# A change to a kernel

A Trainium2 kernel in Tile. Each change is traced through the code before it is run; then its result is given, and at the end why.

## The inputs

From the reference program:

~~~python
D_MODEL = 2048
BATCH = 1
SEQ = 512
DEPTH = 1
CHUNK = 64
N_META = 16
HEAD_DIM = 128
D_ATTN = D_MODEL // 2
ATTN_HEADS = D_ATTN // HEAD_DIM
POOL_WINDOWS = (2, 4, 8, 16)
N_POOL_GROUPS = len(POOL_WINDOWS)
D_POOL = D_MODEL // 2
POOL_GROUP_DIM = D_POOL // N_POOL_GROUPS
D_FF = 11 * D_MODEL // 4
CONV_WIDTH = 3
Q_BLOCK = 128
EPS = 1e-6
SPLIT_SIZES = (D_ATTN, D_ATTN, D_ATTN, ATTN_HEADS, D_POOL, D_MODEL, D_MODEL)
SPLIT_IDX = tuple(int(i) for i in np.cumsum(SPLIT_SIZES)[:-1])
D_IN = sum(SPLIT_SIZES)
F_OFF = 3 * D_ATTN
kernel_name = 'hybrid_fox_pool_convffn'
_drawn_inputs = setup_inputs
def setup_inputs(seed: int = 0) -> dict:
    key = jax.random.key(seed)
    ks = jax.random.split(key, 18)
    f32 = jnp.float32
    nrm = lambda k, shape, s: jax.random.normal(k, shape, f32) * s
    gain = lambda k, n: jnp.ones((DEPTH, n), f32) + nrm(k, (DEPTH, n), 0.02)
    b_in = nrm(ks[4], (DEPTH, D_IN), 0.02)
    f_bias = jax.random.uniform(ks[5], (DEPTH, ATTN_HEADS), f32, 1.0, 5.0)
    b_in = b_in.at[:, F_OFF:F_OFF + ATTN_HEADS].add(f_bias)
    return {
        'x': nrm(ks[0], (BATCH, SEQ, D_MODEL), 1.0),
        'meta_tokens': nrm(ks[1], (N_META, D_MODEL), 1.0),
        'mix_pre_g': gain(ks[2], D_MODEL),
        'w_in': nrm(ks[3], (DEPTH, D_MODEL, D_IN), D_MODEL ** -0.5),
        'b_in': b_in,
        'w_attn_o': nrm(ks[6], (DEPTH, D_ATTN, D_MODEL), D_ATTN ** -0.5),
        'pool_w': nrm(ks[7], (DEPTH, N_POOL_GROUPS, POOL_GROUP_DIM, POOL_GROUP_DIM), POOL_GROUP_DIM ** -0.5),
        'pool_scale': jnp.ones((DEPTH, D_POOL), f32) + nrm(ks[8], (DEPTH, D_POOL), 0.1),
        'w_pool_o': nrm(ks[9], (DEPTH, D_POOL, D_MODEL), D_POOL ** -0.5),
        'w_out': nrm(ks[10], (DEPTH, D_MODEL, D_MODEL), D_MODEL ** -0.5),
        'mix_post_g': gain(ks[11], D_MODEL),
        'ffn_pre_g': gain(ks[12], D_MODEL),
        'w_ffn_up': nrm(ks[13], (DEPTH, D_MODEL, 2 * D_FF), D_MODEL ** -0.5),
        'ffn_conv_w': nrm(ks[14], (DEPTH, CONV_WIDTH, 2 * D_FF), CONV_WIDTH ** -0.5),
        'ffn_conv_b': nrm(ks[15], (DEPTH, 2 * D_FF), 0.02),
        'w_ffn_down': nrm(ks[16], (DEPTH, D_FF, D_MODEL), D_FF ** -0.5),
        'ffn_post_g': gain(ks[17], D_MODEL),
    }
def setup_inputs(seed=0):
    import zlib
    import numpy as np
    out = dict(_drawn_inputs(seed))
    spreads = {}
    factors = {'mix_pre_g': 2.981,
     'mix_post_g': 3.519,
     'ffn_pre_g': 3.493,
     'ffn_conv_b': 3.475,
     'ffn_post_g': 4.884}
    for name, (base, spread) in spreads.items():
        noise = np.random.default_rng([zlib.crc32(name.encode()), seed]).standard_normal(out[name].shape)
        drawn = base * np.exp(spread * noise) if base else spread * noise
        out[name] = __import__('jax').numpy.asarray(drawn.astype(out[name].dtype))
    for name, factor in factors.items():
        out[name] = (out[name] * factor).astype(out[name].dtype)
    return out
~~~

## The kernel

This version passes the check below. Parts that the changes do not touch are left out, as marked.

~~~python
from contextlib import ExitStack
import concourse.bass as bass
import concourse.tile as tile
from concourse import mybir
from concourse._compat import with_exitstack
F32 = mybir.dt.float32
F32R = mybir.dt.float32r
AF = mybir.ActivationFunctionType
OP = mybir.AluOpType
AX = mybir.AxisListType
PSUM = bass.MemoryType.PSUM
DRAM = bass.MemoryType.DRAM
RAW, HI, LO = 6, 4, 4
LOOK = 3
NOUT = 6
P = 128
D = 2048
KT = D // P
META = 16
SEQ = 512
L = META + SEQ
T0 = META - 2
NT = L - T0
NA = 258
# ... lines 25 to 38 stand in the diff
C_G = [64, 80, 96, 112]
C_W = 128
C_B = C_W + 3 * 88
C_PS = C_B + 88
C_BF = C_PS + 8
C_N = C_BF + 1
def f32(ap):
    return ap.bitcast(F32)
@with_exitstack
def block(ctx, tc, xT, win, wf, wao, wpw, wpo, wout, wup, wdn, consts, out):
    nc = tc.nc
    ctx.enter_context(tc.manual_schedule())
    act, dve, pool, pe = nc.scalar, nc.vector, nc.gpsimd, nc.tensor
    cp = ctx.enter_context(tc.tile_pool(name="const", bufs=1))
    fp = ctx.enter_context(tc.tile_pool(name="act", bufs=NF))
# ... lines 54 to 97 stand in the diff
        "out": lambda m: wout[m], "up": lambda m: wup[m], "dn": lambda g, m: wdn[g, m],
    }
    loads, units, base = [], [], []
    for key in order:
# ... lines 102 to 109 stand in the diff
                units.append(("", len(loads)))
                loads.append((srcs[key[0]](*key[1:]), c))
    raws, sources, ready, sums = {}, {}, {}, {}
    at = {"load": 0, "sum": 0, "hi": 0, "lo": 0, "use": 0, "live": 0}
    NU = len(units)
    NL = len(loads)
    def load_next():
        n = at["load"]
        if n < NL:
            src, c = loads[n]
            raw = wp.tile([P, 1024], F32, name="wraw", tag="wraw", bufs=RAW)
            nc.sync.dma_start(raw, src[:, c:c + 1024])
            raws[n] = raw
# ... lines 123 to 143 left out
                    sums[name] = wp.tile([P, 1024], F32, name="wsum", tag="wsum", bufs=2)
# ... lines 145 to 160 left out
    def make_lo():
# ... lines 162 to 164 left out
        lo = wp.tile([P, 1024], F32R, name="wlo", tag="wlo", bufs=LO)
        dve.tensor_tensor(lo, sources.pop(i), f32(ready[i][0]), op=OP.subtract)
        ready[i].append(lo)
        kind, n = units[i]
        last = {"": 0, "S3": 2, "S4": 1, "22": 3}.get(kind)
# ... lines 170 to 179 left out
    def weights(*key, ahead=1):
        n = at["use"]
        assert order[n] == key, (order[n], key)
        at["use"] += 1
        u = base[n]
        prepare(u + (LOOK if ahead else 1), ahead)
        if ahead:
            load_ahead()
        def w(t):
            if t >= 8 and ahead:
                prepare(u + 1 + LOOK)
                load_ahead()
            c = P * (t % 8)
# ... lines 193 to 201 stand in the diff
            prepare(u + i + 1 + LOOK, 0, 1)
            load_ahead()
            hi, lo = ready[u + i]
            return lambda k: (hi[:, P * k:P * (k + 1)], lo[:, P * k:P * (k + 1)])
        return unit
    def last_weights(i):
        at["quarter"] = at.get("quarter", 2 * NL - 16)
        while at["quarter"] < min(2 * NL, 2 * NL - 16 + i + 5):
            q = at["quarter"]
            raw = raw_of(q // 2)[:, 512 * (q % 2):512 * (q % 2 + 1)]
            hi, lo = F("dh", F32R, 512), F("dl", F32R, 512)
            split(raw, hi, lo)
            last_w.append((hi, lo))
# ... lines 215 to 220 left out
    class Side:
        def __init__(self):
            self.gens, self.wait = [], 0.0
        def add(self, gen):
            self.gens.append(gen)
        def tick(self, us):
            if self.gens:
                self.wait -= us
            while self.gens and self.wait <= 0:
                try:
                    self.wait += next(self.gens[0])
                except StopIteration:
                    self.gens.pop(0)
        def finish(self):
            while self.gens:
                self.wait = 0.0
                self.tick(0.0)
    side, side2 = Side(), Side()
    def split(src, hi, lo):
        act.copy(hi, src)
        dve.tensor_tensor(lo, src, f32(hi), op=OP.subtract)
    def mm3(parts, nk, w, x, more=False):
        us = sum(3 * (xs.stop - xs.start) / 2330.0 for _, xs in parts)
        for k in range(nk):
            wh, wl = w(k)
            xh, xl = x(k)
            for j, (a, b) in enumerate(((wh, xh), (wh, xl), (wl, xh))):
                for po, xs in parts:
                    pe.matmul(po, a, b[:, xs], start=k == 0 and j == 0 and not more,
                              stop=k == nk - 1 and j == 2, skip_group_check=more)
            side.tick(us)
            side2.tick(us)
    ones = cp.tile([P, P], F32, name="ones")
# ... lines 254 to 270 stand in the diff
        dve.scalar_tensor_tensor(s, s, -0.5, dst, op0=OP.mult, op1=OP.mult)
        dve.scalar_tensor_tensor(dst, s, 1.5, dst, op0=OP.add, op1=OP.mult)
    FULL = [(slice(248, 512), slice(0, 264)), (slice(512, 776), slice(264, 528))]
    TAIL = [(slice(254, 512), slice(T0, HB)), (slice(512, 768), slice(HB, L))]
    wfr = cp.tile([P, KT * H + KT], F32, name="wfr")
    xr = [F("xr") for _ in range(KT)]
    nc.sync.dma_start(wfr, wf)
    for k in range(KT):
        nc.sync.dma_start(xr[k], xT[k])
# ... lines 280 to 283 left out
    warm = sp.tile([P, 1], F32, name="warm", bufs=1)
    dve.memset(warm, 0.0)
    act.activation(warm, warm, AF.Identity)
    wf_s2 = [wp.tile([P, 8, P], F32R, name="wf_s", tag="wlo", bufs=LO) for _ in range(2)]
    wfr3 = wfr[:, :KT * H].rearrange("p (k m) -> p k m", m=H)
    dve.memset(f32(wf_s2[0]), 0.0)
    pool.memset(f32(wf_s2[1]), 0.0)
    def split_f(t):
# ... lines 292 to 313 stand in the diff
        if k < 2:
            act.activation(xacc[k], xr[k], AF.Square)
        else:
            sq[k] = F("sq")
            if k % 2:
                pool.tensor_tensor(sq[k], xr[k], xr[k], op=OP.mult)
            else:
# ... lines 321 to 339 stand in the diff
    ccol2 = cp.tile([2, H], F32, name="ccol2")
    cmeta = cp.tile([2, H, META], F32, name="cmeta")
# ... lines 342 to 367 stand in the diff
            dve.tensor_copy(nxt[:, :sh], cur[:, :sh])
# ... lines 369 to 378 stand in the diff
        dve.tensor_copy(ccol, pc[:, :32].rearrange("p (i h) -> p i h", h=H))
# ... lines 380 to 422 stand in the diff
        return crow
# ... lines 424 to 435 stand in the diff
        pv = s_ps("pv")
        for j in range(4):
            pe.transpose(pv[:, P * j:P * (j + 1)], vT[:, META + P * j:META + P * (j + 1)], ident)
        split(pv, vh, vl)
        pvm = s_ps("pvm")
        pe.transpose(pvm[:META, :P], vT[:, :META], ident)
        split(pvm[:META, :P], vmh, vml)
        yield 2.0
        p2 = s_ps("p2")
        for j, (a, b) in enumerate(((qh, kh), (qh, kl), (ql, kh))):
            pe.matmul(p2[:, :256], a[:, T0:T0 + P], b[:, :256], start=j == 0, stop=j == 2)
        dve.tensor_copy(s2[:, h, :], p2[:2, :META])
        yield 1.5
        probs = [None] * 4
        for i in (3, 2, 1, 0):
# ... lines 451 to 455 left out
            if i < 3:
                ps = s_ps("ps")
                parts = [(ps[:, :max(nk, 256)], slice(0, max(nk, 256)))]
                pss = ps[:, :nk]
            else:
                ps = mm_ps("ps3")
                parts = [(ps[:, po], xs) for po, xs in FULL]
                pss = ps[:, 248:776]
# ... lines 464 to 479 left out
        for j in (3, 2, 1, 0):
# ... lines 481 to 483 left out
            hi, lo = F("pth", F32R, SEQ), F("ptl", F32R, SEQ)
# ... lines 485 to 487 left out
            split(pt[:, P * j:512], hi[:, P * j:], lo[:, P * j:])
            pth[j], ptl[j] = hi, lo
            yield 1.4
        pm = s_ps("pm")
        for i in range(4):
            pe.transpose(pm[:META, P * i:P * (i + 1)], probs[i][0][:, :META], ident)
        mh, ml = F("pth", F32R, SEQ), F("ptl", F32R, SEQ)
        split(pm[:META], mh[:META], ml[:META])
        yield 3.0
        pa = s_ps("pa")
        steps = [(vmh, vml, mh[:META], ml[:META], 0)]
        for j in range(4):
            c = slice(P * j, P * (j + 1))
            steps.append((vh[:, c], vl[:, c], pth[j], ptl[j], min(P * j, 256)))
# ... lines 502 to 508 stand in the diff
        d2 = cp.tile([2, H, META], F32, name="d2")
        dve.tensor_tensor(d2, ccol2.unsqueeze(2).to_broadcast([2, H, META]), cmeta, op=OP.subtract)
        dve.scalar_tensor_tensor(s2, s2, SCALE, d2, op0=OP.mult, op1=OP.add)
        pool.affine_select(s2, s2, [[0, H], [-1, META]], OP.is_ge, NEG, base=T0, channel_multiplier=1)
        m2 = cp.tile([2, H], F32, name="m2")
        z2 = cp.tile([2, H], F32, name="z2")
        dve.reduce_max(m2, s2, axis=AX.X)
        dve.tensor_tensor(s2, s2, m2.unsqueeze(2).to_broadcast([2, H, META]), op=OP.subtract)
        act.activation(s2, s2, AF.Exp)
        dve.reduce_sum(z2, s2, axis=AX.X)
        dve.reciprocal(z2, z2)
        dve.tensor_tensor(s2, s2, z2.unsqueeze(2).to_broadcast([2, H, META]), op=OP.mult)
        mask = cp.tile([P, H, 2], F32, name="mask")
        m1 = cp.tile([P, H, 2], F32, name="m1")
        on = ones[:, :16].rearrange("p (h q) -> p h q", q=2)
        pool.affine_select(m1, on, [[-META, H], [0, 2]], OP.is_ge, 0.0, base=0, channel_multiplier=1)
        pool.affine_select(mask, m1, [[META, H], [0, 2]], OP.is_ge, 0.0, base=META - 1, channel_multiplier=-1)
        yield 4.0
        pt = s_ps("pt2")
        pe.transpose(pt[:, :2], s2.rearrange("q h k -> q (h k)"), ident[:2, :2])
        bd = cp.tile([P, H, 2], F32, name="bd")
        dve.tensor_tensor(bd, pt[:, :2].unsqueeze(1).to_broadcast([P, H, 2]), mask, op=OP.mult)
        vm = cp.tile([P, P], F32, name="vm")
        pvm = s_ps("pvm2")
        pe.transpose(pvm[:, :P], vmeta.rearrange("p h k -> p (h k)"), ident)
        dve.tensor_copy(vm, pvm[:, :P])
        yield 4.0
        pa = s_ps("pa2")
        pe.matmul(pa[:, :16], vm, bd.rearrange("p h q -> p (h q)"), start=True, stop=True)
# ... lines 538 to 584 stand in the diff
        for a in range(2):
            ps = mm_ps("py")
            mm3([(ps[:, po], xs) for po, xs in TAIL], 2, lambda k: w(4 * g + 2 * a + k),
                lambda k: (dh[2 * g + k], dl[2 * g + k]))
            s = col(C_PS + 2 * g + a)
            hi, lo = F("yh", F32R), F("yl", F32R)
            act.activation(hi[:, T0:], ps[:, 254:768], AF.Identity, scale=s)
# ... lines 592 to 658 stand in the diff
    z_dram = dp.tile([2 * NH, P, NA], F32, name="z_dram")
    hb = [[], []]
    mix = [[None] * KT for _ in range(2)]
    macc = [None, None]
    def mixer_out(i, es):
        w = weights("out", i)
        if len(es) == 2:
            big = mm_ps("pw2")
            pss = [big[:, :NA], big[:, 512:512 + NA]]
        else:
            pss = [s_ps("pw")[:, :NA]]
        mm3([(ps, slice(HALF[e][2], HALF[e][2] + NA)) for e, ps in zip(es, pss)], KT, w,
            lambda k: (mh[k], ml[k]))
        for e, ps in zip(es, pss):
# ... lines 673 to 682 left out
    def mixer_norm(e, mix, acc, pace, pace2):
# ... lines 684 to 686 left out
        xs = [None] * (KT + 3)
# ... lines 688 to 695 left out
        skip = 2 * e or META - T0
# ... lines 697 to 713 left out
        for i in range(KT + 2):
            yield pace2
            if i > 1:
                hl = hb[e][i - 2]
                dve.tensor_tensor(hl[:, NA:], mix[i - 2], f32(hl[:, :NA]), op=OP.subtract)
            if i < KT:
                t = mix[i]
                dve.scalar_tensor_tensor(t, t, col(C_G[2] + i), rs2, op0=OP.mult, op1=OP.mult)
            if 1 <= i <= KT:
                hl = F("h2", F32R, 2 * NA)
                act.copy(hl[:, :NA], mix[i - 1])
                nc.sync.dma_start(h_dram[e, i - 1], mix[i - 1])
                hb[e].append(hl)
    for n, (i, es) in enumerate(out_steps):
        mixer_out(i, es)
        if n == KT - 1:
            side.finish()
# ... lines 731 to 739 stand in the diff
            t13, t24 = F("t13", n=2 * NA), F("t24", n=2 * NA)
            for t, parts in ((t13, ((0, k), (1, k))), (t24, ((1, HK + k), (0, HK + k)))):
                for j, (e, i) in enumerate(parts):
                    nc.sync.dma_start(t[:, NA * j:NA * (j + 1)], h_dram[e, i])
            yield 3.0
            b11, b12, b22, b21 = t13[:, :NA], t13[:, NA:], t24[:, :NA], t24[:, NA:]
            dve.tensor_tensor(b11, b12, b11, op=OP.subtract)
            dve.tensor_tensor(b12, b22, b12, op=OP.subtract)
            h13, h24 = F("h13", F32R, 2 * NA), F("h24", F32R, 2 * NA)
            act.copy(h13, t13)
            dve.tensor_tensor(b22, b22, b11, op=OP.subtract)
            dve.tensor_tensor(b21, b21, b22, op=OP.subtract)
            act.copy(h24, t24)
            yield 2.0
            for names, h, t in ((("T1", "T3"), h13, t13), (("T2", "T4"), h24, t24)):
                lo = F("lt", F32R, 2 * NA)
# ... lines 756 to 759 left out
    def h_block(e, k):
        hl = hb[e][k]
        return hl[:, :NA], hl[:, NA:]
    BLOCKS = {
# ... lines 764 to 768 left out
    def combine(zg, zv, f):
        v, g = F("cv", n=SEQ), F("cv", n=SEQ)
        ms = ((zg, g, f), (zv, v, FT + f))
        for z, a, m in ms:
            act.activation(a, z[:, 2:NT], AF.Identity, scale=col(C_W + 2 * 88 + m), bias=col(C_B + m))
        yield 2.2
        for z, a, m in ms:
            dve.scalar_tensor_tensor(a, z[:, 1:NT - 1], col(C_W + 88 + m), a, op0=OP.mult, op1=OP.add)
            dve.scalar_tensor_tensor(a, z[:, 0:SEQ], col(C_W + m), a, op0=OP.mult, op1=OP.add)
            yield 2.8
        act.activation(g, g, AF.Gelu_apprx_tanh)
        yield 2.8
        dve.tensor_tensor(g, g, v, op=OP.mult)
        nc.gpsimd.dma_start(act_dram[f], g)
        yield 0.1
    def up_half(e, n, m):
        w = weights("up", m)
        ps = s_ps("pu0")[:, :NA]
        z = F("z") if e else F("z0", n=NA)
        if e:
            nc.sync.dma_start(z[:, :NA], z_dram[n])
        mm3([(ps, slice(0, NA))], KT, w, lambda k: h_block(e, k))
        if e:
            act.copy(z[:, NA:NT], ps[:, 2:])
        else:
# ... lines 794 to 825 stand in the diff
            side2.add(sums_of_h(range(KE)))
        for f in range(NH):
            zg, zv = (up_half(e, 2 * f + j, j * FT + f) for j in (0, 1))
            if e == 1:
                side.add(combine(zg, zv, f))
    side2.finish()
    side2.add(sums_of_h(range(KE, HK)))
    side2.finish()
    acts = [[] for _ in range(NG)]
    def act_group(g):
        ys = []
        for f in range(GRP * g, GRP * (g + 1)):
            y = F("y", n=SEQ)
            nc.sync.dma_start(y, act_dram[f])
            ys.append(y)
        yield 3.0
        for y in ys:
            hi, lo = F("fh", F32R, SEQ), F("fl", F32R, SEQ)
            split(y, hi, lo)
# ... lines 845 to 851 stand in the diff
            ps = s_ps("pd")
            mm3([(ps[:, :n], slice(c0, c0 + n))], GRP, lambda k: w(4 * a + k), lambda k: xs[k])
            sink(4 * m4 + a, ps[:, :n])
    def accumulate(i, ps):
        if yacc[i] is None:
            yacc[i] = F("yacc", n=SEQ)
            act.copy(yacc[i], ps)
        else:
            dve.tensor_tensor(yacc[i], yacc[i], ps, op=OP.add)
    for g in range(NG - 1):
        side.finish()
        side.add(act_group(g + 1))
        assert len(acts[g]) == GRP
# ... lines 865 to 868 left out
    def final(c0, accs):
# ... lines 870 to 881 left out
        def scale(eng, i):
# ... lines 883 to 899 left out
    for e in range(2):
        c0 = 256 * e
        acc = F("acc4", n=256)
        accs, todo = [acc], []
# ... lines 904 to 929 left out
def _arrange(inputs):
# ... lines 931 to 934 left out
    cols = np.r_[0:3072, 3080:8200]
# ... lines 936 to 950 left out
    pw = np.stack([stationary(a["pool_w"][0][g]).transpose(1, 0, 2, 3) for g in range(4)])
# ... lines 952 to 978 left out
~~~

## The check

Each version is built for the chip and then run in the instruction-level simulator with its race detector on. The run must end, and the outputs must be finite and agree with the reference within bounds. A version can fail by a data race, a semaphore race, a deadlock, NaN or inf, wrong values, a read of memory that it has not written, or a refusal by the build. The simulator fills memory that was never written with NaN and refuses most reads of bytes that still belong to an earlier tile. Tile gives a tile its slot at its first write; tiles of one tag take their slots in the order in which the code first writes them, while other ready work may be reordered; a deadlock over slots is found when the kernel is built. The race detector takes semaphore waits and drains, with what follows from them, as order. Queue order serves between TensorE's matmuls and transposes, except in the row-tile case below; on another engine it does not order a compute instruction's write after an earlier compute instruction's read, whatever the distance. It also counts as data races, when nothing orders them, two engines on one PSUM bank and 32-partition quadrant, reads included; two matmuls from different row tiles of one tiling mode into one bank and quadrant; and two Pool instructions in which different Q7 cores both read or both write the same 16 partitions, the cores being counted from each operand's start partition. A wait on an engine's compute instruction covers its earlier compute instructions. Most reads of SBUF or PSUM bytes last written under another tensor's name are refused, padding included.

## Change 1, to the kernel above

~~~diff
--- before.py
+++ after.py
@@ -25,14 +25,15 @@
 NB = 256
 HB = T0 + NA
 H2 = L - NA
+XN = L // 2
+HK = KT // 2
 H = 8
 DFF = 5632
 FT = DFF // P
 GRP = 4
 NG = FT // GRP
 EPS = 1e-6
-NF = 63
-NSP = 10
+NF = 64
 NEG = -1e30
 SCALE = P ** -0.5
 C_BIN = 0
@@ -54,44 +55,39 @@
     wp = ctx.enter_context(tc.tile_pool(name="wts", bufs=2))
     sp = ctx.enter_context(tc.tile_pool(name="small", bufs=4))
     psum = ctx.enter_context(ExitStack())
-    pp = psum.enter_context(tc.tile_pool(name="psum", bufs=2, space=PSUM))
     dp = ctx.enter_context(tc.tile_pool(name="dram", bufs=1, space=DRAM))
     def F(name, dt=F32, n=L):
         return fp.tile([P, n], dt, name=name, tag="F")
+    banks = []
+    def psum_banks(name, single):
+        psum.close()
+        banks[:] = psum.enter_context(tc.tile_pool(name=name, bufs=8, space=PSUM)), single
     def mm_ps(name):
-        return pp.tile([P, 1024], F32, name=name, tag="mm", bufs=3)
+        return banks[0].tile([P, 1024], F32, name=name, tag="mm", bufs=3)
     def s_ps(name):
         return banks[0].tile([P, 512], F32, name=name, tag="s", bufs=banks[1])
-    banks = [pp, 2]
+    psum_banks("psum", 8)
     cs = cp.tile([P, C_N], F32, name="cs")
     def col(i, n=1):
         return cs[:, i:i + n]
     order = []
-    for h in range(H):
-        order += [("in", h), ("in", 8 + h), ("in", 16 + h)]
-    LAG = 4
-    for i in range(16 + LAG):
-        if i < 16:
-            order.append(("in", 32 + i))
-        if i >= LAG and (i - LAG) % 2 == 0:
-            order.append(("ao", (i - LAG) // 2))
-    order += [("in", 24 + j) for j in range(8)]
-    LAG2 = 2
-    for i in range(16 + LAG2):
-        if i < 16:
-            order.append(("in", 48 + i))
-        if i == 0:
-            order.append(("pw",))
-        if i >= LAG2 and (i - LAG2) % 2 == 0:
-            order.append(("po", (i - LAG2) // 2))
-    out_steps = [(i, (0,)) for i in (0, 1)] + [(i, (0, 1)) for i in range(2, NOUT)]
+    NC = 4
+    qkv = [t for h in range(H) for t in (h, 8 + h, 16 + h)]
+    xpairs = list(zip(qkv[NC::2], qkv[NC + 1::2]))
+    gates = [(32 + i, 33 + i) for i in range(0, 32, 2)]
+    for i in range(4):
+        xpairs += [(24 + 2 * i, 25 + 2 * i)] + gates[4 * i:4 * i + 4]
+    order += [("in", m) for m in qkv[:NC]]
+    order += [("pair", ("in", a), ("in", b)) for a, b in xpairs]
+    order += [("pw",)] + [("po", j) for j in range(8)] + [("ao", j) for j in range(8)]
+    out_steps = [(i, (0, 1)) for i in range(2, NOUT)] + [(i, (0,)) for i in (0, 1)]
     out_steps += [(i, (0,)) for i in range(NOUT, KT)] + [(i, (1,)) for i in (0, 1, *range(NOUT, KT))]
     order += [("out", i) for i, _ in out_steps]
     NH = 6
-    KE = 5
+    KE, KX = 5, 5
     ups = lambda f0, f1: [("up", s * FT + f) for f in range(f0, f1) for s in (0, 1)]
     order += ups(0, NH) * 2
-    order += [("pair", f) for f in range(NH, FT)]
+    order += [("pair", ("up", f), ("up", FT + f)) for f in range(NH, FT)]
     order += [("dn", g, m) for g in range(NG) for m in range(4)]
     srcs = {
         "in": lambda m: win[m], "ao": lambda c: wao[c], "pw": lambda: wpw, "po": lambda c: wpo[c],
@@ -102,8 +98,8 @@
         base.append(len(units))
         if key[0] == "pair":
             at0 = len(loads)
-            for m in (key[1], FT + key[1]):
-                loads += [(wup[m], 0), (wup[m], 1024)]
+            for src in key[1:]:
+                loads += [(srcs[src[0]](src[1]), c) for c in (0, 1024)]
             units += [(i, at0) for i in ("11", "12", "S2", "S1", "S3", "S4", "22")]
         else:
             for c in (0, 1024):
@@ -193,9 +189,9 @@
             hi, lo = ready[u + t // 8]
             return hi[:, c:c + P], lo[:, c:c + P]
         return w
-    def pair_weights(f):
+    def pair_weights(*key):
         n = at["use"]
-        assert order[n] == ("pair", f), (order[n], f)
+        assert order[n] == ("pair", *key), (order[n], key)
         at["use"] += 1
         u = base[n]
         def unit(i):
@@ -254,17 +250,14 @@
     pool.memset(ones, 1.0)
     ident = cp.tile([P, P], F32, name="ident")
     pool.affine_select(ident, ones, [[1, P]], OP.is_equal, 0.0, base=0, channel_multiplier=-1)
-    def rstd_from(accs, dst, n, ps=None):
-        if ps is None:
-            ps, c0 = s_ps("ps_rs"), 0
-            parts = [(slice(0, n), slice(0, n))]
-        else:
-            c0, parts = 248, FULL
-        for po, c in parts:
+    def rstd_from(accs, dst, n):
+        a, s = F("rs_a", n=n), F("rs_s", n=n)
+        m = n // 2 if n > 512 else n
+        for c in (slice(i, i + m) for i in range(0, n, m)):
+            ps = s_ps("ps_rs")[:, :m]
             for j, t in enumerate(accs):
-                pe.matmul(ps[:, po], ones, t[:, c], start=j == 0, stop=j == len(accs) - 1)
-        a, s = F("rs_a", n=n), F("rs_s", n=n)
-        dve.tensor_scalar(a, ps[:, c0:c0 + n], 1.0 / D, EPS, op0=OP.mult, op1=OP.add)
+                pe.matmul(ps, ones, t[:, c], start=j == 0, stop=j == len(accs) - 1)
+            dve.tensor_scalar(a[:, c], ps, 1.0 / D, EPS, op0=OP.mult, op1=OP.add)
         act.activation(s, a, AF.Sqrt)
         dve.reciprocal(dst, s)
         dve.tensor_tensor(s, a, dst, op=OP.mult)
@@ -292,22 +285,38 @@
         src = wfr3[:, 8 * t:8 * t + 8]
         act.copy(wf_s2[t][:, :, 0:H], src)
         dve.tensor_tensor(wf_s2[t][:, :, 32:32 + H], src, f32(wf_s2[t][:, :, 0:H]), op=OP.subtract)
-    xh = [F("xh", F32R) for _ in range(KT)]
-    xl = [F("xl", F32R) for _ in range(KT)]
+    xb = {}
+    def split_x(k, g):
+        for parts in (((0, 0, XN), (1, XN, L)) if k < HK else ((2, 0, L),)):
+            e, c0, c1 = parts
+            if e < 2:
+                t = F("xb", F32R)
+                hi, lo = t[:, :XN], t[:, XN:]
+                xb[e, k] = hi, lo
+            else:
+                hi, lo = F("xh", F32R), F("xl", F32R)
+                for n in range(2):
+                    c = slice(XN * n, XN * (n + 1))
+                    xb[n, k] = hi[:, c], lo[:, c]
+            act.activation(hi, xr[k][:, c0:c1], AF.Identity, scale=g)
+            dve.scalar_tensor_tensor(lo, xr[k][:, c0:c1], g, f32(hi), op0=OP.mult, op1=OP.subtract)
+    def x_step(pss, w, k):
+        for j, (a, b) in enumerate(((0, 0), (0, 1), (1, 0))):
+            for e in range(2):
+                pe.matmul(pss[e], w[a], xb[e, k][b], start=k == 0 and j == 0, stop=k == KT - 1 and j == 2)
     xacc = [F("acc"), F("acc")]
     sq = {}
     def square_sum(k):
         if k >= 2:
             (pool if k % 2 else dve).tensor_tensor(xacc[k % 2], xacc[k % 2], sq.pop(k), op=OP.add)
-    pf, pq = [s_ps("pf"), s_ps("pf")], mm_ps("pq")
+    pf, pq = ([s_ps(n)[:, :XN] for _ in range(2)] for n in ("pf", "pq"))
     w_f = lambda k: wf_s2[k // 8][:, k % 8]
     w_q = None
     for k in range(KT):
         g = wfr[:, KT * H + k:KT * H + k + 1]
         if k == 0:
             split_f(0)
-        act.activation(xh[k], xr[k], AF.Identity, scale=g)
-        dve.scalar_tensor_tensor(xl[k], xr[k], g, f32(xh[k]), op0=OP.mult, op1=OP.subtract)
+        split_x(k, g)
         if k == 1:
             w_q = weights("in", 0, ahead=0)
             split_f(1)
@@ -321,19 +330,15 @@
                 act.activation(sq[k], xr[k], AF.Square)
         if k >= 3:
             square_sum(k - 3)
-        for j, b in enumerate((xh, xl)):
-            for po, xs in zip(pf, (slice(0, 264), slice(264, L))):
-                pe.matmul(po[:, :264], w_f(k), b[k][:, xs], start=k == 0 and j == 0, stop=k == KT - 1 and j == 1)
+        for j in range(2):
+            for e in range(2):
+                pe.matmul(pf[e], w_f(k), xb[e, k][j], start=k == 0 and j == 0, stop=k == KT - 1 and j == 1)
         for kk in ((), (0, 1))[k == 1] if k < 2 else (k,):
-            for j, (a, b) in enumerate(((0, xh), (0, xl), (1, xh))):
-                for po, xs in TAIL:
-                    pe.matmul(pq[:, po], w_q(kk)[a], b[kk][:, xs], start=kk == 0 and j == 0,
-                              stop=kk == KT - 1 and j == 2)
+            x_step(pq, w_q(kk), kk)
         if k == 7:
             make_lo()
     for k in range(KT - 3, KT):
         square_sum(k)
-    pq = pq[:, 254:768]
     rstd = cp.tile([P, L], F32, name="rstd")
     c_dram = dp.tile([H, L], F32, name="c_dram")
     ccol = cp.tile([P, 4, H], F32, name="ccol")
@@ -342,26 +347,27 @@
     def norm_x():
         dve.tensor_tensor(xacc[0], xacc[0], xacc[1], op=OP.add)
         yield 8.0
-        rstd_from(xacc[:1], rstd, L, mm_ps("ps_rs"))
+        rstd_from(xacc[:1], rstd, L)
     def forget():
-        fx, fa, fb, fc = (F(n)[:H] for n in ("fx", "fa", "fb", "fc"))
+        fx, fa = (wp.tile([P, 1024], F32, name=n, tag="wsum", bufs=2)[:H, :L] for n in ("fx", "fa"))
+        fb, fc = (F(n)[:H] for n in ("fb", "fc"))
         for e in range(2):
-            c = slice(264 * e, 264 * e + 264)
-            act.copy(fa[:, c], pf[e][32:32 + H, :264])
-            dve.tensor_tensor(fx[:, c], fa[:, c], pf[e][:H, :264], op=OP.add)
+            c = slice(XN * e, XN * (e + 1))
+            act.copy(fa[:, c], pf[e][32:32 + H])
+            dve.tensor_tensor(fx[:, c], fa[:, c], pf[e][:H], op=OP.add)
         dve.tensor_tensor(fx, fx, rstd[:H], op=OP.mult)
         act.activation(fx, fx, AF.Identity, bias=cs[:H, C_BF:C_BF + 1])
         act.activation(fa, fx, AF.Abs)
-        yield 2.0
+        yield 1.0
         act.activation(fa, fa, AF.Exp, scale=-1.0)
         dve.tensor_scalar(fb, fa, 1.0, None, op0=OP.add)
         act.activation(fc, fb, AF.Ln)
-        yield 2.0
+        yield 1.0
         dve.tensor_scalar(fb, fb, -1.0, None, op0=OP.add)
         dve.tensor_tensor(fa, fa, fb, op=OP.subtract)
         dve.tensor_tensor(fc, fc, fa, op=OP.add)
         dve.scalar_tensor_tensor(fx, fx, 0.0, fc, op0=OP.min, op1=OP.subtract)
-        yield 2.0
+        yield 1.0
         cur, nxt = fx, fa
         sh = 1
         while sh < L:
@@ -369,10 +375,13 @@
             dve.tensor_tensor(nxt[:, sh:], cur[:, sh:], cur[:, :L - sh], op=OP.add)
             cur, nxt = nxt, (fb if nxt is fa else fa)
             sh *= 2
-            yield 2.0
+            yield 1.0
         nc.gpsimd.dma_start(c_dram, cur)
         nc.gpsimd.dma_start(cmeta, c_dram[:, :META].unsqueeze(0).to_broadcast([2, H, META]))
-        yield 12.0
+        yield 1.0
+    def forget_columns():
+        cur = F("fc")[:H]
+        nc.gpsimd.dma_start(cur, c_dram)
         pc = s_ps("pc")
         for i in range(4):
             pe.transpose(pc[:, 8 * i:8 * i + 8], cur[:, META + P * i:META + P * (i + 1)], ident[:H, :H])
@@ -380,43 +389,131 @@
         pc2 = s_ps("pc2")
         pe.transpose(pc2[:2, :H], cur[:, T0:META], ident[:H, :H])
         dve.tensor_copy(ccol2, pc2[:2, :H])
-    def proj(name, w, full):
-        ps = mm_ps(name)
-        parts = FULL if full else TAIL
-        mm3([(ps[:, po], xs) for po, xs in parts], KT, w, lambda k: (xh[k], xl[k]))
-        return ps[:, 248:776] if full else ps[:, 254:768]
+    def strassen(keys, blocks, n, skip=0, late=None):
+        unit = pair_weights(*keys)
+        a, b, c = (s_ps(x)[:, :n] for x in ("pua", "pub", "puc"))
+        zg, zv = F("z"), F("z")
+        def product(i, ps, block, more=False):
+            mm3([(ps, slice(0, n))], HK, unit(i), blocks[block], more)
+        gl, gr, vl, vr = zg[:, :n], zg[:, n:2 * n - skip], zv[:, :n], zv[:, n:2 * n - skip]
+        p5 = sp.tile([P, XN], F32, name="snap", tag="snap", bufs=1)[:, :n]
+        product(0, a, "11")
+        act.copy(gl, a)
+        product(1, b, "21")
+        if late:
+            side.add(late)
+        product(2, a, "T2", True)
+        act.copy(gr, a[:, skip:])
+        dve.tensor_tensor(gl, gl, b, op=OP.add)
+        product(3, c, "T1")
+        act.copy(p5, c)
+        product(4, a, "T3", True)
+        act.copy(vr, a[:, skip:])
+        product(5, c, "22", True)
+        dve.tensor_tensor(vr, vr, p5[:, skip:], op=OP.add)
+        product(6, a, "T4", True)
+        act.copy(vl, a)
+        dve.tensor_tensor(gr, gr, c[:, skip:], op=OP.add)
+        return zg, zv
+    xts = {}
+    qkv_dram = dp.tile([24, P, L], F32, name="qkv_dram")
+    sig_dram = dp.tile([32, P, L], F32, name="sig_dram")
+    d_dram = dp.tile([8, P, L], F32, name="d_dram")
+    def sums_of_x(ks):
+        for k in ks:
+            for i in (k, HK + k):
+                act.activation(xr[i], xr[i], AF.Identity, scale=wfr[:, KT * H + i:KT * H + i + 1])
+            yield 2.0
+            (b11, b12), (b21, b22) = ((xr[i][:, :XN], xr[i][:, XN:]) for i in (k, HK + k))
+            dve.tensor_tensor(b11, b12, b11, op=OP.subtract)
+            dve.tensor_tensor(b12, b22, b12, op=OP.subtract)
+            h13, h24 = F("h13", F32R), F("h24", F32R)
+            act.copy(h13, xr[k])
+            dve.tensor_tensor(b22, b22, b11, op=OP.subtract)
+            dve.tensor_tensor(b21, b21, b22, op=OP.subtract)
+            act.copy(h24, xr[HK + k])
+            yield 2.0
+            for names, h, t in ((("T1", "T3"), h13, xr[k]), (("T4", "T2"), h24, xr[HK + k])):
+                lo = F("lt", F32R)
+                dve.tensor_tensor(lo, t, f32(h), op=OP.subtract)
+                for j, name in enumerate(names):
+                    c = slice(XN * j, XN * (j + 1))
+                    xts[name, k] = h[:, c], lo[:, c]
+            yield 2.0
+    def pools(j, u):
+        win_ = 2 << (j // 2)
+        a, sh, v = u, 1, 0
+        while sh < win_:
+            b = F("us")
+            if win_ < 16:
+                v += sh
+                dve.tensor_tensor(b[:, v:], a[:, v:], a[:, v - sh:L - sh], op=OP.add)
+            else:
+                dve.tensor_copy(b[:, :sh], a[:, :sh])
+                dve.tensor_tensor(b[:, sh:], a[:, sh:], a[:, :L - sh], op=OP.add)
+            a, sh = b, sh * 2
+            yield 2.5
+        d = F("d")
+        dve.scalar_tensor_tensor(d[:, T0:], a[:, T0:], 1.0 / win_, u[:, T0:], op0=OP.mult, op1=OP.subtract)
+        if win_ == 16:
+            dve.scalar_tensor_tensor(d[:, T0:T0 + 1], a[:, T0:T0 + 1], 1.0 / (T0 + 1), u[:, T0:T0 + 1],
+                                     op0=OP.mult, op1=OP.subtract)
+        nc.gpsimd.dma_start(d_dram[j][:, T0:], d[:, T0:])
+        yield 2.0
+    def x_out(m, z):
+        yield 1.0
+        if m not in qkv[:NC]:
+            dve.tensor_tensor(z, z, rstd, op=OP.mult)
+            yield 2.0
+        act.activation(z, z, AF.Identity if m < 32 else AF.Sigmoid, bias=col(C_BIN + m))
+        if 24 <= m < 32:
+            side2.add(pools(m - 24, z))
+        else:
+            nc.gpsimd.dma_start(qkv_dram[m] if m < 24 else sig_dram[m - 32], z)
+            yield 2.0
+    def x_evac(m, pss):
+        z = F("z")
+        for e in range(2):
+            c = slice(XN * e, XN * (e + 1))
+            dve.tensor_tensor(z[:, c], pss[e], rstd[:, c], op=OP.mult)
+        side.add(x_out(m, z))
+    def d_loads():
+        for j in range(8):
+            t = F("d")
+            nc.sync.dma_start(t[:, T0:], d_dram[j][:, T0:])
+            ds.append(t)
+        yield 0.1
+    ds = []
+    XBLOCKS = {"11": lambda k: xb[0, k], "21": lambda k: xb[0, HK + k], "22": lambda k: xb[1, HK + k]}
+    XBLOCKS.update({n: lambda k, n=n: xts[n, k] for n in ("T1", "T2", "T3", "T4")})
+    side.add(norm_x())
+    side2.add(sums_of_x(range(KX)))
+    for m in qkv[1:NC]:
+        w = weights("in", m)
+        pss = [s_ps("pk")[:, :XN] for _ in range(2)]
+        for k in range(KT):
+            x_step(pss, w(k), k)
+            for lane in (side, side2):
+                lane.tick(6 * XN / 2330.0)
+        if m == qkv[1]:
+            side.finish()
+            x_evac(qkv[0], pq)
+            side.add(forget())
+        x_evac(m, pss)
+    side2.finish()
+    side2.add(sums_of_x(range(KX, HK)))
+    side2.finish()
+    for ma, mb in xpairs:
+        last = (ma, mb) == xpairs[-1]
+        za, zb = strassen((("in", ma), ("in", mb)), XBLOCKS, XN, late=d_loads() if last else None)
+        side.add(x_out(ma, za))
+        side.add(x_out(mb, zb))
+    side.finish()
+    side2.finish()
+    psum_banks("psum2", 2)
     vmeta = cp.tile([P, H, META], F32, name="vmeta")
     ah, al = [None] * H, [None] * H
     s2 = cp.tile([2, H, META], F32, name="s2")
-    def qkv(h):
-        r = {}
-        def evac(nm, base, full, ps):
-            cols = slice(0, L) if full else slice(T0, L)
-            b = col(C_BIN + base + h)
-            t = F("t_" + nm)
-            dve.tensor_tensor(t[:, cols], ps, rstd[:, cols], op=OP.mult)
-            if nm == "v":
-                act.activation(t, t, AF.Identity, bias=b)
-                r["v"] = t
-                dve.tensor_copy(vmeta[:, h, :], t[:, :META])
-            else:
-                hi, lo = F(nm + "h", F32R), F(nm + "l", F32R)
-                act.activation(hi[:, cols], t[:, cols], AF.Identity, bias=b)
-                dve.scalar_tensor_tensor(lo[:, cols], t[:, cols], b, f32(hi[:, cols]), op0=OP.add, op1=OP.subtract)
-                r[nm] = (hi, lo)
-        todo = []
-        for nm, base, full in (("q", 0, False), ("k", 8, True), ("v", 16, True)):
-            if h == 0 and nm == "q":
-                todo.append((nm, base, full, pq))
-                continue
-            todo.append((nm, base, full, proj("p" + nm, weights("in", base + h), full)))
-            if h == 0 and nm == "k":
-                side.finish()
-                side.add(forget())
-            for e in todo:
-                evac(*e)
-            todo = []
-        return r
     def crow_load(h):
         crow = F("crow")
         nc.gpsimd.dma_start(crow, c_dram[h:h + 1, :].to_broadcast([P, L]))
@@ -424,12 +521,19 @@
     def normalise(s, st, nk):
         dve.reciprocal(st[:, 3:4], st[:, 2:3])
         dve.tensor_scalar(s[:, :nk], s[:, :nk], st[:, 3:4], None, op0=OP.mult)
-    def attention(h, r):
+    def attention(h):
+        raw = []
+        for i in range(3):
+            raw.append(F("qkv"))
+            nc.sync.dma_start(raw[i], qkv_dram[8 * i + h])
         crow = crow_load(h)
         yield 3.0
-        qh, ql = r["q"]
-        kh, kl = r["k"]
-        vT = r["v"]
+        (qh, ql), (kh, kl) = parts = [(F(n + "h", F32R), F(n + "l", F32R)) for n in "qk"]
+        for t, hl in zip(raw, parts):
+            split(t, *hl)
+        vT = raw[2]
+        dve.tensor_copy(vmeta[:, h, :], vT[:, :META])
+        ah[h], al[h] = F("ah", F32R), F("al", F32R)
         vh, vl = F("vh", F32R, SEQ), F("vl", F32R, SEQ)
         vmh = sp.tile([META, P], F32R, name="vmh", bufs=2)
         vml = sp.tile([META, P], F32R, name="vml", bufs=2)
@@ -502,7 +606,6 @@
         for n, (a, b, c, d, q0) in enumerate(steps):
             for j, (u, w) in enumerate(((a, c), (a, d), (b, c))):
                 pe.matmul(pa[:, q0:], u, w[:, q0:], start=n == 0 and j == 0, stop=n == 4 and j == 2)
-        ah[h], al[h] = F("ah", F32R), F("al", F32R)
         split(pa, ah[h][:, META:], al[h][:, META:])
         yield 0
     def meta_queries():
@@ -538,47 +641,10 @@
         for h in range(H):
             split(pa[:, 2 * h:2 * h + 2], ah[h][:, T0:META], al[h][:, T0:META])
         yield 0
-    def last_attention(h, r):
-        yield from attention(h, r)
-        yield from meta_queries()
-    side.add(norm_x())
-    for h in range(H):
-        r = qkv(h)
-        side.add(attention(h, r) if h < H - 1 else last_attention(h, r))
-    def gate(name, m):
-        return gate_act(proj(name, weights("in", m), False), m)
-    def gate_act(ps, m):
-        t = F("gt")
-        dve.tensor_tensor(t[:, T0:], ps, rstd[:, T0:], op=OP.mult)
-        act.activation(t[:, T0:], t[:, T0:], AF.Sigmoid, bias=col(C_BIN + m))
-        return t
     def half_proj(name, w, i, xs_h, xs_l):
         ps = mm_ps(name)
         mm3([(ps[:, po], xs) for po, xs in TAIL], 8, lambda k: w(8 * (i % 2) + k), lambda k: (xs_h[k], xs_l[k]))
         return ps[:, 254:768]
-    mp, sig = [], {}
-    mp_dram = dp.tile([NSP, P, NT], F32, name="mp_dram")
-    def mp_load(j):
-        if j < NSP:
-            mp[j] = F("mpl")
-            nc.sync.dma_start(mp[j][:, T0:], mp_dram[j])
-    def mp_store(j):
-        if j < NSP:
-            nc.sync.dma_start(mp_dram[j], mp[j][:, T0:])
-    for i in range(16 + LAG):
-        if i < 16:
-            sig[i] = gate("pga", 32 + i)
-        if i >= LAG:
-            j = i - LAG
-            if j == 0:
-                side.finish()
-            if j % 2 == 0:
-                w = weights("ao", j // 2)
-            ps = half_proj("pao", w, j, ah, al)
-            m = sig.pop(j)
-            dve.tensor_tensor(m[:, T0:], m[:, T0:], ps, op=OP.mult)
-            mp.append(m)
-            mp_store(j)
     yh, yl = [], []
     dh, dl = {}, {}
     def pool_out(g, w):
@@ -592,67 +658,62 @@
             dve.scalar_tensor_tensor(lo[:, T0:], ps[:, 254:768], s, f32(hi[:, T0:]), op0=OP.mult, op1=OP.subtract)
             yh.append(hi)
             yl.append(lo)
-    for j in range(8):
-        ps = proj("pu", weights("in", 24 + j), True)
-        u, d = F("u"), F("d")
-        win_ = 2 << (j // 2)
-        dve.tensor_tensor(u, ps, rstd, op=OP.mult)
-        act.activation(u, u, AF.Identity, bias=col(C_BIN + 24 + j))
-        a, sh, v = u, 1, 0
-        while sh < win_:
-            b = F("us")
-            if win_ < 16:
-                v += sh
-                dve.tensor_tensor(b[:, v:], a[:, v:], a[:, v - sh:L - sh], op=OP.add)
-            else:
-                dve.tensor_copy(b[:, :sh], a[:, :sh])
-                dve.tensor_tensor(b[:, sh:], a[:, sh:], a[:, :L - sh], op=OP.add)
-            a, sh = b, sh * 2
-        dve.scalar_tensor_tensor(d[:, T0:], a[:, T0:], 1.0 / win_, u[:, T0:], op0=OP.mult, op1=OP.subtract)
-        if win_ == 16:
-            dve.scalar_tensor_tensor(d[:, T0:T0 + 1], a[:, T0:T0 + 1], 1.0 / (T0 + 1), u[:, T0:T0 + 1],
-                                     op0=OP.mult, op1=OP.subtract)
+    for j, t in enumerate(ds):
         dh[j], dl[j] = F("dh", F32R), F("dl", F32R)
-        split(d[:, T0:], dh[j][:, T0:], dl[j][:, T0:])
+        split(t[:, T0:], dh[j][:, T0:], dl[j][:, T0:])
+    ds.clear()
+    def lane(n):
+        yield 12.0 * n
+        for h in range(n, H, 2):
+            yield from attention(h)
+        if n:
+            yield from meta_queries()
+    w = weights("pw")
+    for g in range(4):
+        pool_out(g, w)
+        if g == 0:
+            forget_columns()
+    side.add(lane(0))
+    side2.add(lane(1))
+    po_dram = dp.tile([KT, P, L], F32, name="po_dram")
+    sg = {}
+    def gate_load(n):
+        if n < 32:
+            sg[n] = F("sg")
+            nc.sync.dma_start(sg[n], sig_dram[n])
+    gate_load(16)
+    gate_load(17)
+    for j in range(KT):
+        if j % 2 == 0:
+            w = weights("po", j // 2)
+        ps = half_proj("ppo", w, j, yh, yl)
+        gate_load(18 + j)
+        t = sg.pop(16 + j)
+        dve.tensor_tensor(t[:, T0:], t[:, T0:], ps, op=OP.mult)
+        nc.gpsimd.dma_start(po_dram[j][:, T0:], t[:, T0:])
+    side.finish()
+    side2.finish()
+    mh, ml = [], []
+    pl = {}
+    def sum_load(j):
+        if j < KT:
+            gate_load(j)
+            pl[j] = F("pl")
+            nc.sync.dma_start(pl[j][:, T0:], po_dram[j][:, T0:])
+    sum_load(0)
+    sum_load(1)
+    for j in range(KT):
+        if j % 2 == 0:
+            w = weights("ao", j // 2)
+        sum_load(j + 2)
+        ps = half_proj("pao", w, j, ah, al)
+        m, p = sg.pop(j), pl.pop(j)
+        dve.tensor_tensor(m[:, T0:], m[:, T0:], ps, op=OP.mult)
+        dve.tensor_tensor(m[:, T0:], m[:, T0:], p[:, T0:], op=OP.add)
+        mh.append(F("mh", F32R))
+        ml.append(F("ml", F32R))
+        split(m[:, T0:], mh[j][:, T0:], ml[j][:, T0:])
     HALF = [(0, NA, T0), (H2 - T0, NA, H2)]
-    mh, ml = [None] * KT, [None] * KT
-    def split_m(e, ks):
-        o, n, c = HALF[e]
-        for k in ks:
-            if e == 0:
-                mh[k], ml[k] = F("mh", F32R), F("ml", F32R)
-            s = slice(c + 2 * e, c + n)
-            split(mp[k][:, s], mh[k][:, s], ml[k][:, s])
-    for i in range(16 + LAG2):
-        mp_load(i)
-        if i < 16:
-            ps = proj("pgp", weights("in", 48 + i), False)
-            if i == 0:
-                w = weights("pw")
-                for g in range(4):
-                    pool_out(g, w)
-            sig[i] = gate_act(ps, 48 + i)
-        if i >= LAG2:
-            j = i - LAG2
-            if j % 2 == 0:
-                w = weights("po", j // 2)
-            ps = half_proj("ppo", w, j, yh, yl)
-            t = sig.pop(j)
-            dve.tensor_tensor(t[:, T0:], t[:, T0:], ps, op=OP.mult)
-            dve.tensor_tensor(mp[j][:, T0:], mp[j][:, T0:], t[:, T0:], op=OP.add)
-            mp_store(j)
-        if i == 16:
-            for k in range(NSP):
-                mp_load(k)
-            split_m(0, range(NSP, 14))
-            split_m(0, range(NSP))
-        if i == 17:
-            split_m(0, (14, 15))
-    def split_m_later():
-        for k in range(KT):
-            yield 1.0
-            split_m(1, [k])
-    side.add(split_m_later())
     r_dram = dp.tile([KT, P, SEQ], F32, name="r_dram")
     h_dram = dp.tile([2, KT, P, NA], F32, name="h_dram")
     act_dram = dp.tile([FT, P, SEQ], F32, name="act_dram")
@@ -731,9 +792,7 @@
             side.add(mixer_norm(0, mix[0], macc[0], 1.7, 1.5))
     side.finish()
     side.add(mixer_norm(1, mix[1], macc[1], 1.7, 1.5))
-    psum.close()
-    banks[:] = psum.enter_context(tc.tile_pool(name="psum2", bufs=8, space=PSUM)), 8
-    HK = KT // 2
+    psum_banks("psum3", 8)
     ts = {}
     def sums_of_h(ks):
         for k in ks:
@@ -794,32 +853,6 @@
             act.copy(z, ps)
             nc.gpsimd.dma_start(z_dram[n], z)
         return z
-    def up_pair(f, late=None):
-        unit = pair_weights(f)
-        a, b, c = (s_ps(n)[:, :NA] for n in ("pua", "pub", "puc"))
-        zg, zv = F("z"), F("z")
-        def product(i, ps, block, more=False):
-            mm3([(ps, slice(0, NA))], HK, unit(i), BLOCKS[block], more)
-        gl, gr, vl, vr = zg[:, :NA], zg[:, NA:NT], zv[:, :NA], zv[:, NA:NT]
-        p5 = sp.tile([P, NA], F32, name="snap", tag="snap", bufs=2)
-        product(0, a, "11")
-        act.copy(gl, a)
-        product(1, b, "21")
-        if late:
-            side.add(late)
-        product(2, a, "T2", True)
-        act.copy(gr, a[:, 2:])
-        dve.tensor_tensor(gl, gl, b, op=OP.add)
-        product(3, c, "T1")
-        act.copy(p5, c)
-        product(4, a, "T3", True)
-        act.copy(vr, a[:, 2:])
-        product(5, c, "22", True)
-        dve.tensor_tensor(vr, vr, p5[:, 2:], op=OP.add)
-        product(6, a, "T4", True)
-        act.copy(vl, a)
-        dve.tensor_tensor(gr, gr, c[:, 2:], op=OP.add)
-        side.add(combine(zg, zv, f))
     for e in range(2):
         if e == 1:
             side.finish()
@@ -845,7 +878,8 @@
             acts[g].append((hi, lo))
             yield 2.0
     for f in range(NH, FT):
-        up_pair(f, act_group(0) if f == FT - 1 else None)
+        zg, zv = strassen((("up", f), ("up", FT + f)), BLOCKS, NA, 2, act_group(0) if f == FT - 1 else None)
+        side.add(combine(zg, zv, f))
     def down(g, m4, xs, c0, n, sink):
         w = weights("dn", g, m4)
         for a in range(4):
~~~

### Trace

1. Hunks in order.
- Constants: adds `XN` = 264 and `HK` = 8; `NF` 63→64; `NSP` goes.
- Pools: `psum_banks` reopens PSUM; the first pool has 8 single banks under tag `s`.
- Order and loads: `pair` keys become generic, and in, pw, po, ao, out are reordered.
- `rstd_from`: two column halves, one bank each.
- x split: `xb` blocks and `x_step`; `pf` and `pq` are bank pairs.
- `forget`: `fx`, `fa` move to tag `wsum`, yields shrink, `forget_columns` is split off.
- New: `strassen`, `sums_of_x`, `pools`, `x_out`, `d_loads`, and DRAM tensors for q/k/v, gates and d.
- Attention reads DRAM, two lanes run, and po comes before ao.
- `up_pair` becomes `strassen(..., NA, 2, ...)`; tag `snap` has bufs 1.

2. SBUF bytes. F: 64 × 2112 = 135168. Tag `wraw` 6 × 4096, `wsum` 2 × 4096, `wlo` 4 × 4096, and hi taken as 4 × 4096: 65536. Constants: `cs` 1984, `ones` and `ident` 1024, `wfr` 576, `rstd` 2112, `ccol` 128, `ccol2` 32, `cmeta`, `vmeta`, `s2`, `d2` 2048, `m2` and `z2` 64, `mask`, `m1`, `bd` 192, `vm` 512: 8672. Small: `warm` 32, `snap` 1056, `vmh` and `vml` 2048. Sum: 212512. The Trainium skill (SBUF page) leaves about 208 KiB = 212992. That leaves a few hundred bytes for the unseen small tiles; a `[P,4]` statistic in six buffers takes 192. The change itself adds 2112 − 1056 = 1056 bytes. It fits narrowly on the printed lines.

3. PSUM. Phase one: `pf` 2 + `pq` 2 = 4 of 8. Then `pk` takes 2, with `rstd_from` in two further steps; both fit. `strassen` takes 3. Phase two: 3 × 2 + 2 = 8 banks. `half_proj` holds one mm tile over its ticks and each lane can hold one `ps3`: three of three. Printed s tiles in a lane (`pv`, then `pvm`) are each read before the next is needed. Whether `ps` is held over a yield lies in left-out lines; even then it is one per lane, two of two.

4. Does the Winograd algebra hold for x? `(b11, b12)` are the halves of `xr[k]` and `(b21, b22)` those of `xr[HK + k]`. After the four subtractions: b11 = T1, b12 = B22 − B12 = T3, b22 = B22 − T1 = T2, b21 = B21 − T2 = T4. The second tile holds (b21, b22), so names `("T4", "T2")` match; the h code has the order (b22, b21) and names T2, T4. `h24` is copied after both writes. "11", "21", "22" map to `xb[0,k]`, `xb[0,HK+k]`, `xb[1,HK+k]`. With skip 0, `z` covers 264 + 264 = 528 columns, all written. The algebra matches.

5. Accumulation: `product(2, a, "T2", True)` has no start, so it adds where the first product set the written bits. a, b, c are separate banks, so no start clears another group's bits. `x_step` starts each of its two banks once.

6. Scaling: `x_evac` multiplies by `rstd` for the first four, and `x_out` skips exactly `qkv[:NC]`. The q/k/v bias column is `C_BIN + m`. Gates 32..47 go to sig 0..15 and are used by ao as `sg.pop(j)`; 48..63 go to 16..31 and are used by po as `16 + j`. `gate_load` fetches 16, 17, then 18 + j up to 31. In the ao loop `sum_load` fetches 0..15. Every pop finds its key.

7. The F count in the first phase. `xr` 16, `xb` 16, `xh` and `xl` 16 = 48. Each finished `sums_of_x` step nets +2. At k = 4: 56 + `h13`, `h24`, `lt` = 59. Live then are z1, z2, `fb`, `fc`: 63, and the second `lt` comes after the last read of `xr[k]`. It stays at or under 64.

8. The pair phase: 8 `xb` + 16 `xh`/`xl` + 32 sums = 56. With zg, zv, a pending pair and a pool chain of three the total is at most 63. Do the eight d loads of the last pair fit? They are added after product 1, when the eight "11" tiles have had their last read: 48 + zg + 8 + zv = 58. That closes.

9. `fx` and `fa` occupy both `wsum` slots. Can a sum for the first pair be written while a later-issued forget step still holds one? A tick is 6·264/2330 = 0.680. After `norm_x` the wait is −0.158. In m = qkv[2], `x_out(0)` takes ticks k0 and k1, and forget starts at k4 with −0.557. Three yields and ten scan steps follow. `fx` is last read at the first scan step (n = 3), k ≈ 8. The scan alternates `fa`, `fb`, so `fa` is last read at n = 12: (12 − 0.557)/0.680 = 16.8, 17 ticks on, hence k = 5 of qkv[3].

10. For qkv[3] (units u, u+1) the pair starts at u+2. `weights` prepares to u+3, unit "12"; the S2 unit, u+4, comes at `t >= 8`, after `fa` is free. The deciding lines of `prepare` are left out: its `ahead` argument could draw S2 in earlier, with one slot free. The margin is a few ticks, so this remains open as a deadlock risk.

11. Lanes. `meta_queries` runs in `side2`, reads `s2` and `vmeta` of all heads and writes into `ah` and `al` of all heads. Is lane 0 fully issued first? Both lanes have four heads with the same yields; lane 1 begins with `yield 12.0`; each tick serves `side` first, and `side.finish()` precedes `side2.finish()`. Lane 0 ends first. `vmh` and `vml` have two buffers, one per lane.

12. F in the lanes: `yh`, `yl` 16; finished `ah`, `al` at most 14; per lane at most four probs, eight `pth`/`ptl` and two `vh`/`vl` = 14; gates 3. Sum: 61. The ao loop: 16 + 32 + about 6. Both fit.

13. DRAM reads: `d_dram[j][:, T0:]` is stored by `pools`, the last of which is issued in the three gate pairs before that of `d_loads` (24 against 57 in lane time). `qkv_dram` and `sig_dram` are complete after both finishes. `po_dram` is written from `T0` and read from `T0`. `c_dram` is stored in `forget` before `forget_columns`, whose `ccol` precedes both lanes.

14. `out_steps` still has 16 steps for half 0, then 12 for half 1; `weights` follows the same list. `mh` is written whole from T0, covering both halves.

15. Weighing: no certain fault appears. The riskiest new access is `fa` in a `wsum` slot, closed on the printed lines by the shortened `yield 1.0` steps against `if t >= 8 and ahead`. Next comes the SBUF total, closed by snap's `bufs=1`. The forecast is a pass, with deadlock over `wsum` as the main alternative.

Verdict before the run: it passes the check (chance of passing: 70 in 100).

### Result

The version passed the check.

## Why change 1 passed

A near version deadlocked:

~~~text
DeadlockException: Deadlock detected!
Tile wraw_976 (needed by I-977, InstDMACopy from kernel.py::117) is waiting for a slot of tag 'wraw' (without tag= or offset=, a tile's tag is its name) of pool 'wts' (bufs=6); all of that tag's slots are held by wraw_461, wraw_463, wraw_465, wraw_536, wraw_623, wraw_709.
Tile wsum_855 (needed by I-857, InstTensorTensor from kernel.py::142) is waiting for a slot of tag 'wsum' (without tag= or offset=, a tile's tag is its name) of pool 'wts' (bufs=2); all of that tag's slots are held by fa_662, wsum_854.
If the tiles on a line above must be live at the same time, raise bufs= for their tag or give some of them another tag.
[cut]
~~~

From that version to this one (the hunks that bear on the fault; 7 others are left out):

~~~diff
--- before.py
+++ after.py
@@ -359,14 +359,14 @@
         act.activation(fx, fx, AF.Identity, bias=cs[:H, C_BF:C_BF + 1])
         act.activation(fa, fx, AF.Abs)
-        yield 2.0
+        yield 1.0
         act.activation(fa, fa, AF.Exp, scale=-1.0)
         dve.tensor_scalar(fb, fa, 1.0, None, op0=OP.add)
         act.activation(fc, fb, AF.Ln)
-        yield 2.0
+        yield 1.0
         dve.tensor_scalar(fb, fb, -1.0, None, op0=OP.add)
         dve.tensor_tensor(fa, fa, fb, op=OP.subtract)
         dve.tensor_tensor(fc, fc, fa, op=OP.add)
         dve.scalar_tensor_tensor(fx, fx, 0.0, fc, op0=OP.min, op1=OP.subtract)
-        yield 2.0
+        yield 1.0
         cur, nxt = fx, fa
         sh = 1
@@ -376,8 +376,11 @@
             cur, nxt = nxt, (fb if nxt is fa else fa)
             sh *= 2
-            yield 2.0
+            yield 1.0
         nc.gpsimd.dma_start(c_dram, cur)
         nc.gpsimd.dma_start(cmeta, c_dram[:, :META].unsqueeze(0).to_broadcast([2, H, META]))
-        yield 12.0
+        yield 1.0
+    def forget_columns():
+        cur = F("fc")[:H]
+        nc.gpsimd.dma_start(cur, c_dram)
         pc = s_ps("pc")
         for i in range(4):
~~~

The riskiest change puts `fa` under tag `wsum`, `bufs=2`, which the pair weights' sums also use. `fa` is last read at the tenth scan step, after twelve yields. The printed `yield 1.0` lines make that 12 µs. `forget` starts at k = 4 of `qkv[2]` with wait −0.557, so 17 ticks of 0.680 later, at k = 5 of `qkv[3]`, `fa` is done. The first pair's S2 unit comes due at t = 8 there. The near version's message numbers two sums 854 and 855, with no tile between them, which suggests that S2 and S1 are drawn together.

In the near version the same twelve yields are 2.0 each, 24 µs. After `qkv[3]` 5.09 µs remain, or 15 pair ticks of 0.340: k = 6 of the pair's second product. `fx` is free well before t = 8 of `qkv[3]`, so one sum fits there, but the other finds `fa` still in its slot. The message says this: wsum_855 waits while `fa_662, wsum_854` hold the tag. That these sums are S1 and S2 is likely; the body of `prepare` is left out. The release of `fa` is issued behind the waiting sum, and wraw_976 is probably a follow-on.

The rule comes from the check and the message: a slot is taken at first write, in code order within a tag, and a cycle is found at build. The shorter yields, in the two hunks printed above, move the last read of `fa` ahead of the second sum.

On a chip. No chip run of this version is shown, and a pass in the simulator leaves that open.

The trace in hindsight. The forecast was right. Steps 9 and 10 decided it: the last read of `fa` was put at k = 5 of `qkv[3]`, before the S2 unit at `t >= 8`. Those numbers recount correctly. Step 10 asked only about S2 and did not count the second sum, for which the slot of `fa` is needed; its open doubt about `prepare`, which rests on left-out lines, is settled by the pass. Step 7 is false in "Live then are z1, z2, `fb`, `fc`: 63": `fc` is last read after two yields, at k = 7 of `qkv[2]`, long before k = 4 of the sums, so the count is at most 62. The narrow SBUF sum of step 2, with unseen small tiles, is settled for the build, as is the one about `ps` in step 3.

To carry over. When a side generator's scratch moves into a pool tag that the main stream also fills, add up its yields against the ticks and check that its last read is issued before the main stream's next first write that needs the slot.
